# A change to a kernel

A Trainium2 kernel in Tile. Each change is traced through the code before it is run; then its result is given, and at the end why.

## The inputs

From the reference program:

~~~python
D_MODEL = 1024
BATCH = 1
SEQ = 512
DEPTH = 2
MLA_HEADS = 8
QK_NOPE_DIM = 64
QK_ROPE_DIM = 32
V_HEAD_DIM = 64
Q_LORA_RANK = 384
KV_LORA_RANK = 256
ROPE_THETA = 10000.0
Q_BLOCK = 128
MLA_WIDTH = MLA_HEADS * V_HEAD_DIM
POOL_WINDOWS = (2, 4, 8, 16)
POOL_GROUP_DIM = 64
POOL_WIDTH = len(POOL_WINDOWS) * POOL_GROUP_DIM
SG_HEADS = 4
SG_HEAD_DIM = 64
SG_WIDTH = SG_HEADS * SG_HEAD_DIM
SG_CHUNK = 128
D_MIX = MLA_WIDTH + POOL_WIDTH + SG_WIDTH
IN_COLS = Q_LORA_RANK + KV_LORA_RANK + QK_ROPE_DIM + POOL_WIDTH + 2 * SG_WIDTH
D_FF = -(-(8 * D_MODEL) // (3 * 256)) * 256
EPS = 1e-6
GRID_W = 64
CTX_LEN = 256
N_EVEN = (DEPTH + 1) // 2
N_ODD = DEPTH // 2
H_A = 4
DK_A = 128
DV_A = 128
H_B = 4
DK_B = 64
DV_B = 128
CONV_W = 3
CHUNK = 32
MIX_W = H_A * DV_A + H_B * DV_B
N_HEADS_C = 8
N_KV_C = 2
GROUP_C = N_HEADS_C // N_KV_C
HEAD_DIM = 128
AXIS_DIM = HEAD_DIM // 2
D_QKV_C = (N_HEADS_C + 2 * N_KV_C) * HEAD_DIM
D_FF_2 = ((8 * D_MODEL // 3 + 255) // 256) * 256
def setup_inputs(seed=0):
    out = dict(first_inputs(seed))
    for name, value in second_inputs(seed + 1).items():
        if name != "x":
            out[name + "_2"] = value
    return out
def setup_inputs(seed=0):
    import zlib
    import numpy as np
    out = dict(_drawn_inputs(seed))
    spreads = {}
    factors = {'q_norm': 8.0,
     'kv_norm': 6.834,
     'norm_g_2': 2.742,
     'hgrn_lb_2': 4.798,
     'ab_out_g_2': 8.0,
     'attn_qk_g_2': 8.0}
    for name, (base, spread) in spreads.items():
        noise = np.random.default_rng([zlib.crc32(name.encode()), seed]).standard_normal(out[name].shape)
        drawn = base * np.exp(spread * noise) if base else spread * noise
        out[name] = __import__('jax').numpy.asarray(drawn.astype(out[name].dtype))
    for name, factor in factors.items():
        out[name] = (out[name] * factor).astype(out[name].dtype)
    return out
~~~

## The kernel

This version passes the check below. Parts that the changes do not touch are left out, as marked.

~~~python
from contextlib import ExitStack
import numpy as np
import concourse.bass as bass
import concourse.tile as tile
from concourse import mybir
F32 = mybir.dt.float32
F32R = mybir.dt.float32r
I32 = mybir.dt.int32
AF = mybir.ActivationFunctionType
ALU = mybir.AluOpType
AX = mybir.AxisListType
PSUM = bass.MemoryType.PSUM
P = 128
S = 512
SC = 256
T2 = S + SC
KD = 8
NF = 22
# ... lines 19 to 25 stand in the diff
    kt = w.shape[0] // P
    wz = np.concatenate([w, np.zeros((w.shape[0], 1), w.dtype)], axis=1)
    out = []
    for c in cols:
        b = wz[:, np.asarray(c)].reshape(kt, P, -1).transpose(1, 0, 2)
        out.append(b.reshape(-1))
    return out
def _rng(a, n=P):
    return list(range(a, a + n))
def _down(w):
    out, f = [], 0
    for g in GROUPS:
        b = w[f * P:(f + g) * P].reshape(g, P, KD, P)
        for d in range(0, KD, 2):
            out.append(b[:, :, d:d + 2].transpose(1, 2, 0, 3).reshape(-1))
# ... lines 41 to 43 left out
class _Units:
    def __init__(self, src):
        self.src, self.at, self.parts = src, 0, []
    def add(self, key, arrs):
        for n, b in enumerate(arrs):
            OFF[(self.src, key, n)] = self.at
            self.at += b.size
            self.parts.append(b.reshape(-1))
    def array(self):
        return np.concatenate(self.parts)
def _ffn(w, l, wg, wu, wd):
# ... lines 55 to 58 left out
    for n, grp in enumerate(GROUPS):
        for _ in range(grp):
# ... lines 61 to 63 left out
def _pack_first(i):
# ... lines 65 to 67 left out
    w = _Units("w1")
    for l in range(2):
        wi = i["w_in"][l]
        t1, t2 = _rng(640, 16), _rng(656, 16)
        w.add(("kv", l), _units(wi, [_rng(384), _rng(512)]))
# ... lines 73 to 79 left out
        for h in range(8):
            b = h * 96
            hc.append(_rng(b, 64) + _rng(b + 64, 16) + _rng(b + 80, 16) + _rng(b + 80, 16) + _rng(b + 64, 16))
# ... lines 83 to 88 left out
        w.add(("sgv", l), list(wi[:, 1184:1440].reshape(2, 4, P, 256).transpose(0, 2, 1, 3)))
        w.add(("o", l), _units(i["w_o"][l], [_rng(d * P) for d in range(8)]))
        _ffn(w, l, i["w_gate"][l], i["w_up"][l], i["w_down"][l])
    a["w1"] = w.array()
# ... lines 93 to 105 left out
    v.append(_cols(i["final_norm"]))
# ... lines 107 to 109 left out
V1 = dict(mix=0, q=8, kv=11, pool=13, sg=15, ffn=17)
NV1 = 25
def _pack_second(i):
# ... lines 113 to 150 left out
    a["vec2"] = np.concatenate(v, axis=1)
    return a
V2 = dict(c=0, adab=16, ng=112, conv=176, gb=188, lb=189, og=213, qk=221)
NV2 = 223
def _constants():
# ... lines 156 to 165 left out
    for j in range(2):
        rows = np.zeros((P, S), np.float32)
        for k in range(2):
            wdw = (2, 4, 8, 16)[2 * j + k]
            lo = np.clip(t - wdw // 2, 0, S)
            hi = np.clip(t + wdw - wdw // 2, 0, S)
            rows[64 * k:64 * k + 64] = 1.0 / (hi - lo).astype(np.float32)
        cnt.append(rows)
    m = np.arange(P)
    same = (m[:, None] // 32) == (m[None, :] // 32)
# ... lines 176 to 199 left out
class Body:
    def __init__(self, tc, ctx, ap):
# ... lines 202 to 204 left out
        pool = lambda name, bufs=1, **k: ctx.enter_context(tc.tile_pool(name=name, bufs=bufs, **k))
        self.pc = pool("const")
        self.pw = pool("weights")
        self.cst = self.pc.tile([P, 132], F32, tag="cst", name="cst")
        nc.sync.dma_start(self.cst, ap["cst"])
        self.ident = self.cst[:, 0:P]
# ... lines 211 to 214 left out
        self.vec2 = self.pc.tile([P, NV2], F32, tag="vec2", name="vec2")
        nc.sync.dma_start(self.vec2, ap["vec2"])
        self.epsc = self.pc.tile([P, 1], F32, tag="epsc", name="epsc")
        nc.vector.memset(self.epsc, EPS)
        self.ada = [self.pc.tile([P, 48, 2], F32, tag=f"ada{l}", name=f"ada{l}") for l in range(2)]
        self.mod = [[self.pc.tile([P, 8, 2], F32, tag=f"mod{l}{j}", name=f"mod{l}{j}") for j in range(4)] for l in range(2)]
    def nm(self, s):
        self.n += 1
        return f"{s}_{self.n}"
# ... lines 224 to 230 stand in the diff
        nc.scalar.activation(hi[:, :n], raw[:, :n], AF.Copy)
        nc.vector.tensor_tensor(lo[:, :n], raw[:, :n], hi[:, :n].bitcast(F32), ALU.subtract)
        return hi, lo
    def mm(self, out, ah, al, bh, bl, start, stop):
        t = self.nc.tensor
        t.matmul(out, ah, bh, start=start, stop=False, skip_group_check=True)
        t.matmul(out, ah, bl, start=False, stop=False, skip_group_check=True)
        t.matmul(out, al, bh, start=False, stop=stop, skip_group_check=True)
    def split(self, hi, lo, src):
        nc = self.nc
        nc.scalar.activation(hi, src, AF.Copy)
        nc.vector.tensor_tensor(lo, src, hi.bitcast(F32), ALU.subtract)
    def split_scaled(self, hi, lo, src, col):
        nc = self.nc
        nc.scalar.activation(hi, src, AF.Copy, scale=col)
        nc.vector.scalar_tensor_tensor(lo, src, col, hi.bitcast(F32), ALU.mult, ALU.subtract)
    def banks(self, n, pairs=0):
        es = ExitStack()
        self.ps = es.enter_context(self.tc.tile_pool(name=self.nm("psum"), bufs=1, space=PSUM, reuse_waits="tile"))
        self.nb, self.np2 = n, pairs
        return es
    def aux(self):
        return self.ps.tile([P, 512], F32, tag="b", bufs=self.nb, name=self.nm("b"))
    def pair(self):
        return self.ps.tile([P, 2, 512], F32, tag="p", bufs=self.np2, name=self.nm("p"))
    def mmtile(self):
        return Banks(self.aux(), self.aux())
    def rstd(self, out, v):
        nc = self.nc
        nc.scalar.activation(out, v, AF.Ln)
        nc.scalar.activation(out, out, AF.Exp, scale=-0.5)
    def load_x(self):
        for k in range(KD):
            self.nc.sync.dma_start(self.x[k], self.ap["xT"][k * P:(k + 1) * P, :])
    def feed1(self, k, gcol, h, sq, acc):
        nc = self.nc
        xs = self.x[k]
        if k == 0:
            nc.scalar.activation(acc, xs, AF.Square)
        else:
            t = sq.tile([P, S], F32, tag="sq", bufs=2, name=self.nm("sq"))
            nc.scalar.activation(t, xs, AF.Square)
            nc.gpsimd.tensor_tensor(acc, acc, t, ALU.add)
        if h is not None:
            self.split_scaled(h[k][0], h[k][1], xs, self.vec1[:, gcol + k:gcol + k + 1])
    def stats1(self, pool, acc):
        nc = self.nc
        ps = self.aux()
        nc.tensor.matmul(ps, self.ones, acc, start=True, stop=True)
        v = pool.tile([P, S], F32, tag="v1", bufs=1, name=self.nm("v1"))
        r = pool.tile([P, S], F32, tag="r1", bufs=1, name=self.nm("r1"))
        nc.vector.tensor_scalar(v, ps, 1.0 / 1024, EPS, ALU.mult, ALU.add)
        self.rstd(r, v)
        return v, r
    def rope_table(self, pool):
        nc = self.nc
        pt = pool
        bt = self.bt
        hp = slice(64, P)
        pi = pt.tile([P, S], I32, tag="pi", name="pi")
        a = pt.tile([P, S], F32, tag="pa", name="pa")
        k = pt.tile([P, S], F32, tag="pk", name="pk")
        u = pt.tile([P, S], F32, tag="pu", name="pu")
# ... lines 294 to 310 left out
    def mixer1(self, l, h, acc):
        nc, tc = self.nc, self.tc
        vb = l * NV1
        es = ExitStack()
        p = es.enter_context(tc.tile_pool(name=f"mix{l}", bufs=1, reuse_waits="tile"))
        T = lambda tag, bufs=1, shape=(P, S), dt=F32: p.tile(list(shape), dt, tag=tag, bufs=bufs, name=self.nm(tag))
        R = lambda tag, bufs=1, shape=(P, S): T(tag, bufs, shape, F32R)
# ... lines 318 to 325 stand in the diff
            for t in range(4):
                nc.tensor.matmul(ps[:, 2 * t:2 * t + 2], src[0:1, t * P:(t + 1) * P], self.ones[0:1, 0:2],
                                 start=(t == 0), stop=(t == 3), skip_group_check=True)
            nc.vector.tensor_copy(dst, ps[:, 0:8:2])
        def project(key, u):
            ps = self.aux()
            wh, wl = self.wload("w1", (key, l), u)
            for k in range(KD):
# ... lines 334 to 342 stand in the diff
                hl.append((hi, lo))
                q = X()
                nc.scalar.activation(q, ps, AF.Square)
                if a is not None:
                    nc.gpsimd.tensor_tensor(q, q, a, ALU.add)
                a = q
            return hl, a
        def lora_norm(name, a, n):
            pst = self.aux()
            nc.tensor.matmul(pst, self.ones, a, start=True, stop=True)
            rr = T(f"{name}r")
            nc.vector.scalar_tensor_tensor(rr, pst, 1.0 / n, v1, ALU.mult, ALU.add)
# ... lines 355 to 361 stand in the diff
        kr, kr2 = X(), X()
        nc.vector.tensor_tensor(kr[64:96], ps[64:96], tr[64:96], ALU.mult)
        nc.vector.tensor_tensor(kr2[64:96], ps[96:128], tr[96:128], ALU.mult)
# ... lines 365 to 371 stand in the diff
        column(rc[:, 4:8], r)
        wv = self.wload("w1", ("uv", l))
        vh, vl = R("vh", 1, (P, 4, S)), R("vl", 1, (P, 4, S))
        for t in range(4):
            ps = self.aux()
            ts = slice(t * P, (t + 1) * P)
            for k in range(2):
# ... lines 379 to 385 stand in the diff
            self.wkq = wk
            ps = self.aux()
            for k in range(2):
                c = slice(k * P, k * P + P)
                self.mm(ps, wk[0][:, c], wk[1][:, c], ckv[k][0], ckv[k][1], k == 0, k == 1)
            for hh in range(2):
                kh, kl = R("kTh", 3), R("kTl", 3)
                for o in (64, 96):
                    nc.sync.dma_start(kh[o:o + 32].bitcast(F32), krh[64:96].bitcast(F32))
                    nc.sync.dma_start(kl[o:o + 32].bitcast(F32), krl[64:96].bitcast(F32))
                kt = X()[0:64]
                q = slice(64 * hh, 64 * hh + 64)
                nc.vector.tensor_tensor(kt, ps[q], rkv[q], ALU.mult)
                self.split(kh[0:64], kl[0:64], kt)
                kT[2 * j + hh] = (kh, kl)
        def qprep(h_):
            wq = self.wkq
            ps = self.aux()
            for k in range(3):
                o = 256 + (h_ % 2) * 384 + k * P
                c = slice(o, o + P)
                self.mm(ps, wq[0][:, c], wq[1][:, c], cq[k][0], cq[k][1], k == 0, k == 2)
            qt = X()
            nc.vector.tensor_tensor(qt, ps, tq, ALU.mult)
# ... lines 410 to 442 stand in the diff
            dps = []
            for j in range(2):
                ps = project("pool", j)
                z, s2, s4, d = X(W), X(W), X(W), X()
                nc.vector.memset(z[:, 0:8], 0.0)
                nc.vector.memset(z[:, 8 + S:], 0.0)
                nc.vector.tensor_tensor(z[:, 8:8 + S], ps, r, ALU.mult)
                nc.sync.dma_start(d, self.ap["cnt"][:, j * S:(j + 1) * S])
                g = nc.gpsimd
                g.tensor_tensor(s2[:, 1:W], z[:, 0:W - 1], z[:, 1:W], ALU.add)
                g.tensor_tensor(s4[:, 2:W - 1], s2[:, 1:W - 2], s2[:, 3:W], ALU.add)
                if j == 1:
                    g.tensor_tensor(s2[:, 4:W - 3], s4[:, 2:W - 5], s4[:, 6:W - 1], ALU.add)
                    g.tensor_tensor(s4[64:P, 8:W - 8], s2[64:P, 4:W - 12], s2[64:P, 12:W - 4], ALU.add)
                g.tensor_tensor(d[0:64], s2[0:64, 8:8 + S], d[0:64], ALU.mult)
                g.tensor_tensor(d[64:P], s4[64:P, 8:8 + S], d[64:P], ALU.mult)
                g.tensor_tensor(d, d, z[:, 8:8 + S], ALU.subtract)
                dps.append(d)
            return sm, dps
        def pooling_out(sm, dps):
            for j in range(2):
                ps = self.aux()
                nc.tensor.matmul(ps, sm[:, j * P:(j + 1) * P], dps[j], start=True, stop=True)
                self.split_scaled(h[4 + j][0], h[4 + j][1], ps, vcol("pool", j))
        def gating():
            us = []
            for j in range(2):
                ps = project("sgu", j)
                u = X()
                nc.vector.tensor_tensor(u, ps, r, ALU.mult)
                us.append(u)
            ws = [self.wload("w1", ("sgv", l), n) for n in range(2)]
            vt = [X().rearrange("p (t d) -> p t d", d=256) for _ in range(2)]
            for t in range(4):
                ps = self.aux()[:, :256]
                ts = slice(t * P, (t + 1) * P)
                for k in range(KD):
                    wh, wl = ws[k // 4]
                    c = slice((k % 4) * 256, (k % 4) * 256 + 256)
                    self.mm(ps, h[k][0][:, ts], h[k][1][:, ts], wh[:, c], wl[:, c], k == 0, k == KD - 1)
                nc.scalar.activation(vt[t // 2][:, t % 2, :], ps, AF.Gelu_apprx_tanh, scale=rc[:, 4 + t:5 + t])
            for u in us:
                nc.scalar.activation(u, u, AF.Gelu_apprx_tanh)
            vr = T("sgr", 1, (P, 16))
            for t in range(2):
                q = X()
                nc.gpsimd.tensor_tensor(q.rearrange("p (t d) -> p t d", d=256), vt[t], vt[t], ALU.mult)
                nc.vector.tensor_reduce(vr[:, 8 * t:8 * t + 8], q.rearrange("p (g d) -> p g d", d=64), AX.X, ALU.add)
            nc.vector.tensor_scalar(vr, vr, 1.0 / 64, EPS, ALU.mult, ALU.add)
            self.rstd(vr, vr)
            for t in range(2):
                v = vt[t].rearrange("p t (g d) -> p (t g) d", d=64)
                nc.vector.tensor_tensor(v, v, vr[:, 8 * t:8 * t + 8].unsqueeze(2).to_broadcast([P, 8, 64]), ALU.mult)
            return us, vt
        def gating_out(us, vt):
            sm = T("wsp", 1, (P, 4 * P))
            nc.sync.dma_start(sm, self.ap["sm1"][:, l * 768 + 256:(l + 1) * 768])
            bs = T("bs", 1, (P, 2, P))
            for g in range(4):
                o = (l * 4 + g) * P
                nc.sync.dma_start(bs[64 * (g % 2):64 * (g % 2) + 64, g // 2, :],
                                  self.ap["bs"][:, o:o + P].partition_broadcast(64).rearrange("q o s -> q (o s)"))
            for j in range(2):
                ps = self.aux()
                for g in (2 * j, 2 * j + 1):
                    o = 64 * (g % 2)
                    for c in range(4):
                        nc.tensor.matmul(ps[o:o + 64, c * P:(c + 1) * P], vt[c // 2][:, c % 2, g * 64:(g + 1) * 64],
                                         sm[:, g * P:(g + 1) * P], start=(c == 0), stop=(c == 3), skip_group_check=True)
                m = X()
                nc.vector.scalar_tensor_tensor(m.rearrange("p (c q) -> p c q", c=4), ps.rearrange("p (c q) -> p c q", c=4),
                                               vcol("sg", j), bs[:, j, :].unsqueeze(1).to_broadcast([P, 4, P]),
                                               ALU.mult, ALU.add)
# ... lines 516 to 573 stand in the diff
                    wh, wl = self.wload("w1", ("d", l, gi), d // 2, 2 * g * P)
                for k in range(g):
# ... lines 576 to 583 stand in the diff
        eb = ExitStack()
        pb = eb.enter_context(tc.tile_pool(name="blk1", bufs=1, side="right"))
        self.x = [pb.tile([P, S], F32, tag=f"x{k}", name=f"x{k}") for k in range(KD)]
        self.bt = pb.tile([P, S], F32, tag="bt", name="bt")
        acc = pb.tile([P, S], F32, tag="acc", name="acc")
        ea = ExitStack()
        pa = ea.enter_context(tc.tile_pool(name="ha", bufs=1))
        ha = [(pa.tile([P, S], F32R, tag=f"hah{k}", name=f"hah{k}"), pa.tile([P, S], F32R, tag=f"hal{k}", name=f"hal{k}"))
              for k in range(KD)]
        es = ExitStack()
        p0 = es.enter_context(tc.tile_pool(name="start", bufs=1))
        for k in range(KD):
            nc.sync.dma_start(self.x[k], self.ap["xT"][k * P:(k + 1) * P, :])
            self.feed1(k, V1["mix"], ha, p0, acc)
# ... lines 598 to 600 left out
        for l in range(2):
            vb = l * NV1
            mix = self.mixer1(l, ha, acc)
            ef = ExitStack()
            pf = ef.enter_context(tc.tile_pool(name=f"ffn{l}", bufs=1, reuse_waits="tile", side="right"))
            hb = [(pf.tile([P, S], F32R, tag=f"hbh{k}", name=f"hbh{k}"), pf.tile([P, S], F32R, tag=f"hbl{k}", name=f"hbl{k}"))
                  for k in range(KD)]
            self.out1(l, mix, lambda k: self.feed1(k, vb + V1["ffn"], hb, pf, acc))
            if l == 0:
                feed = lambda k: self.feed1(k, NV1 + V1["mix"], ha, pf, acc)
            else:
                ea.close()
                self.second_begin()
                feed = lambda k: self.feed1(k, 0, None, pf, acc)
            self.ffn1(pf, hb, acc, feed, l)
            if l == 0:
                ef.close()
        self.second(pf, acc, ef, eb, eps)
    def ada_setup(self, p):
# ... lines 620 to 646 stand in the diff
        for n, m in ((0, 1), (1, 2), (2, 4), (3, 5)):
            o = V2["ng"] + (l * 4 + n) * 8
            g = self.vec2[:, o:o + 8].unsqueeze(2).to_broadcast([P, 8, 2])
            src = a[:, m * 8:m * 8 + 8, :]
            if n in (0, 2):
                nc.vector.scalar_tensor_tensor(self.mod[l][n], src, 1.0, g, ALU.add, ALU.mult)
            else:
                nc.vector.tensor_tensor(self.mod[l][n], src, g, ALU.mult)
    def shift2(self, l, m):
        sh = self.ada[l][:, m * 8:m * 8 + 8, :]
        self.split(self.hh[:, :, SC:SC + 2], self.hl[:, :, SC:SC + 2], sh)
    def feed2(self, k, xs, l, n, acc, tmp=None):
        nc = self.nc
        for s, x in xs.items():
            o, w, ho = ((SC, S, SC + 2), (0, SC, 0))[s]
            if k == 0:
                nc.scalar.activation(acc[:, o:o + w], x, AF.Square)
            else:
                t = (tmp or self.T)()
                nc.scalar.activation(t[:, :w], x, AF.Square)
                nc.gpsimd.tensor_tensor(acc[:, o:o + w], acc[:, o:o + w], t[:, :w], ALU.add)
            self.split_scaled(self.hh[:, k, ho:ho + w], self.hl[:, k, ho:ho + w], x, self.mod[l][n][:, k, s:s + 1])
    def stats2(self, acc, o, w, div=1024):
        nc = self.nc
        for a in range(o, o + w, 256):
            ps = self.aux()
            nc.tensor.matmul(ps[:, :256], self.ones, acc[:, a:a + 256], start=True, stop=True)
            nc.scalar.activation(acc[:, a:a + 256], ps[:, :256], AF.Ln, scale=1.0 / div, bias=self.epsc)
        nc.scalar.activation(acc[:, o:o + w], acc[:, o:o + w], AF.Exp, scale=-0.5)
    SEG = ((0, SC + 2), (SC + 2, S))
    SEGL = ((SC, SC + 2), (2 * SC + 2, SC))
    def proj2(self, seg, key, u=0):
        nc = self.nc
        ps = self.mmtile()
        wh, wl = self.wload("w2", key, u)
        self.mm2(ps, wh, wl, 0, [(self.hh[:, k, :], self.hl[:, k, :]) for k in range(KD)], seg)
        return ps
    def mm2(self, ps, wh, wl, off, xs, seg):
        t = self.nc.tensor
        n = len(xs)
        for k, (xh, xl) in enumerate(xs):
            s = slice(off + k * P, off + (k + 1) * P)
            for w, x, st, en in ((wh, xh, k == 0, False), (wh, xl, False, False), (wl, xh, False, k == n - 1)):
                for b, (o, w_) in enumerate(seg):
                    t.matmul(ps[:, b, :w_], w[:, s], x[:, o:o + w_], start=st, stop=en, skip_group_check=True)
    def T(self, dt=F32):
        return self.ar.tile([P, self.width], dt, tag="t", bufs=self.nslots, name=self.nm("t"))
    def small(self, n):
        return self.ar.tile([P, n], F32, tag=f"small{n}", bufs=6, name=self.nm("sml"))
    def scaled(self, out, ps, r, bias=True):
# ... lines 697 to 707 left out
    def tokens(self, out, src, eng):
        nc = self.nc
        for a, n in ((0, 2), (2, 4)):
            pt = self.aux()
            for t in range(n):
                nc.tensor.transpose(pt[:, t * P:(t + 1) * P], src[:, (a + t) * P:(a + t + 1) * P], self.ident)
            o = out[:, a:a + n, :]
            v = pt[:, :n * P].rearrange("p (t e) -> p t e", e=P)
# ... lines 716 to 719 left out
    def mixer_ab(self, r):
        nc = self.nc
        T = self.T
        c2 = lambda n, k: self.vec2[:, V2[n] + k:V2[n] + k + 1]
        lbv = self.vec2[:, V2["lb"]:V2["lb"] + 24].rearrange("p (d n h) -> p d n h", d=2, n=3)
# ... lines 725 to 737 left out
        ps = self.proj2(self.SEG, "bg")
# ... lines 739 to 751 left out
        nc.scalar.activation(ab, ab, AF.Exp, scale=-1.0)
        nc.scalar.activation(ab, ab, AF.Ln, bias=self.ones[G, 0:1])
# ... lines 754 to 794 left out
        nc.scalar.activation(em, em, AF.Exp, scale=-1.0)
# ... lines 796 to 803 left out
        pt = self.aux()
# ... lines 805 to 833 left out
        def hgrn_in(h):
# ... lines 835 to 855 left out
            for d in range(2):
# ... lines 857 to 862 left out
                mid, last = ((15, 31), (16, 0))[d]
# ... lines 864 to 882 left out
                kt = T()[:, :T2].rearrange("p (t e) -> p t e", e=P)
# ... lines 884 to 888 left out
        def hgrn_core(h, v, res):
# ... lines 890 to 894 left out
            for d in range(2):
                q, k, kt, al = res[d]
                m = amask[d][:, :T2].rearrange("p (t e) -> p t e", e=P)
                for a, n in ((0, 2), (2, 4)):
                    ps = self.aux()
                    for t in range(n):
                        c = slice((a + t) * P, (a + t + 1) * P)
                        nc.tensor.matmul(ps[:, t * P:(t + 1) * P], k[:, c], q[:, c], start=(t == 0), stop=(t == n - 1),
                                         skip_group_check=True)
# ... lines 904 to 907 left out
            R = [None, None]
            po = [None, None]
            for i in range(6):
                for d in range(2):
                    q, k, kt, al = res[d]
# ... lines 913 to 959 left out
        def mlstm_pair(j):
            kt = T()[:, :T2].rearrange("p (t e) -> p t e", e=P)
# ... lines 962 to 974 left out
        def mlstm_head(h, kt, qw, dec):
            j, hh = h // 2, h % 2
# ... lines 977 to 1004 left out
            po = [None, None]
# ... lines 1006 to 1050 left out
        def finish(h, o):
            sq = T()[:, :T2].rearrange("p (t e) -> p t e", e=P)
# ... lines 1053 to 1058 left out
            hi, lo = T(F32R), T(F32R)
            for a, n in ((0, 2), (2, 4)):
                pt = self.aux()
# ... lines 1062 to 1069 left out
        mix = []
        for h in range(4):
            gate(h)
            if h % 2 == 0:
                pr = mlstm_pair(h // 2)
# ... lines 1075 to 1109 left out
    def out2(self, key, mix, seg, o, w, acc):
        nc = self.nc
        ys = []
        for d in range(KD):
            ps = self.mmtile()
            wh, wl = self.wload("w2", key, d)
# ... lines 1116 to 1124 left out
    def ffn2(self, l, r, seg, lat, acc):
# ... lines 1126 to 1136 left out
        fi = 0
        for gi, g in enumerate(GROUPS):
            hid = []
            for f in range(g):
# ... lines 1141 to 1153 left out
                hi, lo = self.T(F32R), self.T(F32R)
# ... lines 1155 to 1161 left out
            for d in range(0, KD, 2):
                wh, wl = self.wload("w2", ("d", l, gi), d // 2, 2 * g * P)
# ... lines 1164 to 1178 left out
    def mixer_c(self, r):
        nc = self.nc
        T = self.T
# ... lines 1182 to 1186 left out
        def headnorm(z, zb, w, n):
            sq = T()
# ... lines 1189 to 1203 left out
        ks = []
        for n in range(2):
# ... lines 1206 to 1210 left out
            hi, lo = tile_(f"kh{n}", T2, 1, F32R), tile_(f"kl{n}", T2, 1, F32R)
            self.split(hi, lo, z)
            ks.append((hi, lo))
        vs = []
        for n in range(2):
# ... lines 1216 to 1218 left out
            hi, lo = tile_(f"vh{n}", T2, 1, F32R), tile_(f"vl{n}", T2, 1, F32R)
            for a, m in ((0, 2), (2, 4)):
                pt = self.aux()
                for t in range(m):
                    nc.tensor.transpose(pt[:, t * P:(t + 1) * P], z[:, (a + t) * P:(a + t + 1) * P], self.ident)
                c = slice(a * P, (a + m) * P)
                self.split(hi[:, c], lo[:, c], pt[:, :m * P])
            vs.append((hi, lo))
        qs = []
        for h in range(8):
            ps = self.proj2(self.SEGL, "cq", h)
# ... lines 1230 to 1237 left out
            hi, lo = T(F32R), T(F32R)
            self.split(hi, lo, z)
            qs.append((hi, lo))
        scale = float(P ** -0.5)
        mix = []
        for h in range(8):
            (kh, kl), (vh, vl), (qh, ql) = ks[h // 4], vs[h // 4], qs[h]
            po = self.aux()
            for qp in range(2):
                pth, ptl = tile_("pth", 6 * 256, 2, F32R), tile_("ptl", 6 * 256, 2, F32R)
                pth, ptl = (x.rearrange("p (k q) -> p k q", q=256) for x in (pth, ptl))
                for q in range(2):
                    pss = self.pair()
                    s = slice((2 * qp + q) * P, (2 * qp + q + 1) * P)
                    for x, y, st, en in ((qh, kh, True, False), (qh, kl, False, False), (ql, kh, False, True)):
                        for b in range(2):
                            nc.tensor.matmul(pss[:, b, :384], x[:, s], y[:, b * 384:(b + 1) * 384], start=st, stop=en,
                                             skip_group_check=True)
                    sc = self.small(4)
                    nc.vector.tensor_reduce(sc[:, 0:1], pss[:, :, :384], AX.XY, ALU.max, negate=True)
                    nc.vector.tensor_scalar(sc[:, 0:1], sc[:, 0:1], scale, None, ALU.mult)
                    pr = tile_("z", T2, 3)
                    nc.scalar.activation(pr.rearrange("p (b k) -> p b k", b=2), pss[:, :, :384], AF.Exp, bias=sc[:, 0:1],
                                         scale=scale, accum_out=sc[:, 1:2])
                    nc.vector.reciprocal(sc[:, 2:3], sc[:, 1:2])
                    nc.vector.tensor_scalar(pr, pr, sc[:, 2:3], None, ALU.mult)
                    for a in (0, 3):
                        pt = self.aux()
                        for k in range(3):
                            nc.tensor.transpose(pt[:, k * P:(k + 1) * P], pr[:, (a + k) * P:(a + k + 1) * P], self.ident)
                        c = slice(q * P, (q + 1) * P)
                        self.split(pth[:, a:a + 3, c], ptl[:, a:a + 3, c], pt[:, :384].rearrange("p (k q) -> p k q", k=3))
                s = slice(qp * 256, qp * 256 + 256)
                for k in range(6):
                    c = slice(k * P, (k + 1) * P)
                    self.mm(po[:, s], vh[:, c], vl[:, c], pth[:, k, :], ptl[:, k, :], k == 0 and qp == 0, k == 5)
            hc = slice(SC + 2, T2 + 2)
            self.split(self.hh[:, h, hc], self.hl[:, h, hc], po)
            mix.append((self.hh[:, h, :], self.hl[:, h, :]))
        return mix
    def arena(self, name, slots, width=780):
        es = ExitStack()
        self.ar = es.enter_context(self.tc.tile_pool(name=name, bufs=1, reuse_waits="tile"))
# ... lines 1281 to 1283 left out
    def second_begin(self):
        nc, tc = self.nc, self.tc
        self.e2 = ExitStack()
        pb = self.e2.enter_context(tc.tile_pool(name="blk2", bufs=1, reuse_waits="tile"))
        self.dr = self.e2.enter_context(tc.tile_pool(name="dram", bufs=1, space=bass.MemoryType.DRAM))
# ... lines 1289 to 1294 stand in the diff
        for k in range(KD):
            c = p.tile([P, SC], F32, tag="cx", bufs=2, name=self.nm("cx"))
            nc.sync.dma_start(c, self.ap["ctxT"][k * P:(k + 1) * P, :])
            self.feed2(k, {1: c}, 0, 0, self.accs[0], lambda: p.tile([P, SC], F32, tag="cs", bufs=1, name=self.nm("cs")))
        self.shift2(0, 0)
        self.stats2(self.accs[0], 0, SC)
        es.close()
    def second(self, pf, acc, ef, eb, eps):
# ... lines 1303 to 1305 left out
        for i in range(4):
            t = self.dr.tile([KD, P, T2], F32, tag=f"xd{i}", name=f"xd{i}")
            spill.append((lambda k, t=t: t[k, :, SC:], lambda k, t=t: t[k, :, :SC]))
# ... lines 1309 to 1313 left out
        v, r = self.stats1(pf, acc)
        for k in range(KD):
# ... lines 1316 to 1318 left out
            self.feed2(k, {0: xs}, 0, 0, n0, lambda: pf.tile([P, S], F32, tag="sq", bufs=2, name=self.nm("sq")))
# ... lines 1320 to 1327 left out
        mix = self.mixer_ab(n0)
        y = self.out2("abo", mix, self.SEGM, 0, T2, na)
        self.post(y, na, self.mod[0][1], spill[0], spill[1], lambda k, xs: self.feed2(k, xs, 0, 2, n0))
        self.shift2(0, 3)
        norms(2)
# ... lines 1333 to 1338 stand in the diff
        norms(2)
        ea.close()
        eps.close()
        eps = self.banks(4, 2)
        ea = self.arena("mixc", 20, S)
        mix = self.mixer_c(n0)
        y = self.out2("co", mix, ((SC + 2, SC), (2 * SC + 2, SC)), SC, S, na)
# ... lines 1346 to 1364 left out
def kernel(**inputs):
    import concourse.bacc as bacc
    from concourse.bass_utils import run_bass_kernel_spmd
    arrays = pack(inputs)
    nc = bacc.Bacc("TRN2", target_bir_lowering=False, num_devices=1)
# ... lines 1370 to 1376 stand in the diff
~~~

## The check

Each version is built for the chip and then run in the instruction-level simulator with its race detector on. The run must end, and the outputs must be finite and agree with the reference within bounds. A version can fail by a data race, a semaphore race, a deadlock, NaN or inf, wrong values, a read of memory that it has not written, or a refusal by the build. The simulator fills memory that was never written with NaN and refuses most reads of bytes that still belong to an earlier tile. Tile gives a tile its slot at its first write; tiles of one tag take their slots in the order in which the code first writes them, while other ready work may be reordered; a deadlock over slots is found when the kernel is built.

## Change 1, to the kernel above

~~~diff
--- before.py
+++ after.py
@@ -19,7 +19,8 @@
 EPS = 1e-6
 WU = 1024
 GROUPS = [4, 4, 4, 4, 4, 2]
-XS = 9
+XS = 14
+RAW = 3
 def _cols(v):
     return np.ascontiguousarray(v.reshape(-1, P).T)
 def _units(w, cols):
@@ -224,7 +225,7 @@
     def wload(self, src, key, u=0, n=WU):
         nc = self.nc
         off = OFF[(src, key, u)]
-        raw = self.pw.tile([P, WU], F32, tag="raw", bufs=3, name=self.nm("raw"))
+        raw = self.pw.tile([P, WU], F32, tag="raw", bufs=RAW, name=self.nm("raw"))
         hi = self.pw.tile([P, WU], F32R, tag="whi", bufs=2, name=self.nm("whi"))
         lo = self.pw.tile([P, WU], F32R, tag="wlo", bufs=2, name=self.nm("wlo"))
         nc.sync.dma_start(raw[:, :n], self.ap[src][off:off + P * n].rearrange("(p n) -> p n", p=P))
@@ -318,8 +319,6 @@
         W = S + 16
         X = lambda n=S, dt=F32: p.tile([P, W], dt, tag="t", bufs=XS, name=self.nm("t"))[:, :n]
         vcol = lambda n, j: self.vec1[:, vb + V1[n] + j:vb + V1[n] + j + 1]
-        v1, r = self.stats1(p, acc)
-        nc.vector.tensor_scalar(v1, v1, EPS, None, ALU.mult)
         rc = T("rc", 1, (P, 8))
         def column(dst, src):
             ps = self.aux()
@@ -334,9 +333,9 @@
                 s = slice(k * P, (k + 1) * P)
                 self.mm(ps, wh[:, s], wl[:, s], h[k][0], h[k][1], k == 0, k == KD - 1)
             return ps
-        def lora(name, n):
-            hl, a = [], None
-            for j in range(n // P):
+        def lora(name, n, upto=None, hl=(), a=None):
+            hl = list(hl)
+            for j in range(len(hl), upto or n // P):
                 ps = project(name, j)
                 hi, lo = R(f"{name}h{j}"), R(f"{name}l{j}")
                 self.split_scaled(hi, lo, ps, vcol(name, j))
@@ -355,7 +354,8 @@
             self.rstd(rr, rr)
             return rr
         ckv, skv = lora("kv", 256)
-        rkv = lora_norm("kv", skv, 256)
+        v1, r = self.stats1(p, acc)
+        nc.vector.tensor_scalar(v1, v1, EPS, None, ALU.mult)
         ps = project("kr", 0)
         tr = X()
         nc.vector.tensor_tensor(tr, self.bt, r, ALU.mult)
@@ -365,7 +365,9 @@
         nc.vector.tensor_tensor(kr[64:96], kr[64:96], kr2[64:96], ALU.add)
         krh, krl = T("krh", 1, (P, S), F32R), T("krl", 1, (P, S), F32R)
         self.split(krh[64:96], krl[64:96], kr[64:96])
-        cq, sq = lora("q", 384)
+        cq, sq = lora("q", 384, 2)
+        rkv = lora_norm("kv", skv, 256)
+        cq, sq = lora("q", 384, 3, cq, sq)
         tq = lora_norm("q", sq, 384)
         nc.vector.scalar_tensor_tensor(tq, self.bt, float(96 ** -0.5), tq, ALU.mult, ALU.mult)
         column(rc[:, 0:4], rkv)
@@ -379,7 +381,6 @@
                 c = slice(k * S, (k + 1) * S)
                 self.mm(ps, ckv[k][0][:, ts], ckv[k][1][:, ts], wv[0][:, c], wv[1][:, c], k == 0, k == 1)
             self.split_scaled(vh[:, t, :], vl[:, t, :], ps, rc[:, t:t + 1])
-        mixm = [(R(f"mh{j}"), R(f"ml{j}")) for j in range(4)]
         kT, qT = {}, {}
         def kprep(j):
             wk = self.wload("w1", ("kq", l), j)
@@ -410,33 +411,44 @@
             qh, ql = R("qh", 2), R("ql", 2)
             self.split(qh, ql, qt)
             qT[h_] = (qh, ql)
-        def attend(h_):
+        def attend(h_, qp, po):
             j, hh = h_ // 2, h_ % 2
-            (qh, ql), kt = qT.pop(h_), kT.pop(h_)
-            po = self.aux()
-            for qp in range(2):
-                pth, ptl = R("pth", 2, (P, 4, 256)), R("ptl", 2, (P, 4, 256))
-                for q in range(2):
-                    pss = self.aux()
-                    s = slice((2 * qp + q) * P, (2 * qp + q + 1) * P)
-                    self.mm(pss, qh[:, s], ql[:, s], kt[0], kt[1], True, True)
-                    sc = T("smx", 6, (P, 4))
-                    nc.vector.tensor_reduce(sc[:, 0:1], pss, AX.X, ALU.max, negate=True)
-                    pr = X()
-                    nc.scalar.activation(pr, pss, AF.Exp, bias=sc[:, 0:1], accum_out=sc[:, 1:2])
-                    nc.vector.reciprocal(sc[:, 2:3], sc[:, 1:2])
-                    nc.vector.tensor_scalar(pr, pr, sc[:, 2:3], None, ALU.mult)
-                    pt = self.aux()
-                    for k in range(4):
-                        nc.tensor.transpose(pt[:, k * P:(k + 1) * P], pr[:, k * P:(k + 1) * P], self.ident)
-                    s = slice(q * P, (q + 1) * P)
-                    self.split(pth[:, :, s], ptl[:, :, s], pt.rearrange("p (k q) -> p k q", k=4))
-                s = slice(qp * 256, qp * 256 + 256)
-                c = slice(j * P, (j + 1) * P)
+            if qp == 0:
+                if 0 < h_ < 7:
+                    if h_ % 2 == 1:
+                        kprep(j + 1)
+                    qprep(h_ + 1)
+            (qh, ql), kt = qT[h_], kT[h_]
+            prs = []
+            for q in range(2):
+                pss = self.aux()
+                s = slice((2 * qp + q) * P, (2 * qp + q + 1) * P)
+                self.mm(pss, qh[:, s], ql[:, s], kt[0], kt[1], True, True)
+                sc = T("smx", 6, (P, 4))
+                nc.vector.tensor_reduce(sc[:, 0:1], pss, AX.X, ALU.max, negate=True)
+                pr = X()
+                nc.scalar.activation(pr, pss, AF.Exp, bias=sc[:, 0:1], accum_out=sc[:, 1:2])
+                nc.vector.reciprocal(sc[:, 2:3], sc[:, 1:2])
+                nc.vector.tensor_scalar(pr, pr, sc[:, 2:3], None, ALU.mult)
+                prs.append(pr)
+            yield
+            pth, ptl = R("pth", 2, (P, 4, 256)), R("ptl", 2, (P, 4, 256))
+            for q, pr in enumerate(prs):
+                pt = self.aux()
                 for k in range(4):
-                    self.mm(po[:, s], vh[:, k, c], vl[:, k, c], pth[:, k, :], ptl[:, k, :], k == 0 and qp == 0, k == 3)
-            o = slice(64 * hh, 64 * hh + 64)
-            self.split(mixm[j][0][o], mixm[j][1][o], po[o])
+                    nc.tensor.transpose(pt[:, k * P:(k + 1) * P], pr[:, k * P:(k + 1) * P], self.ident)
+                s = slice(q * P, (q + 1) * P)
+                self.split(pth[:, :, s], ptl[:, :, s], pt.rearrange("p (k q) -> p k q", k=4))
+            yield
+            if qp == 0:
+                po[h_] = self.aux()
+            s = slice(qp * 256, qp * 256 + 256)
+            c = slice(j * P, (j + 1) * P)
+            for k in range(4):
+                self.mm(po[h_][:, s], vh[:, k, c], vl[:, k, c], pth[:, k, :], ptl[:, k, :], k == 0 and qp == 0, k == 3)
+            if qp == 1:
+                o = slice(64 * hh, 64 * hh + 64)
+                self.split(h[j][0][o], h[j][1][o], po.pop(h_)[o])
         def pooling():
             sm = T("wp", 1, (P, 2 * P))
             nc.sync.dma_start(sm, self.ap["sm1"][:, l * 768:l * 768 + 256])
@@ -516,58 +528,68 @@
                 nc.gpsimd.tensor_tensor(m, m, us[j], ALU.mult)
                 self.split(h[6 + j][0], h[6 + j][1], m)
         kprep(0)
+        pl = pooling()
         qprep(0)
-        pl = gt = None
-        for n in range(8):
-            if n % 2 == 1 and n < 7:
-                kprep(n // 2 + 1)
-            if n < 7:
-                qprep(n + 1)
-            attend(n)
-            if n == 0:
-                pl = pooling()
-            if n == 2:
-                gt = gating()
-                pooling_out(*pl)
-                gating_out(*gt)
+        qprep(1)
+        gt = gating()
+        po = {}
+        fill = iter([lambda: pooling_out(*pl), lambda: gating_out(*gt)])
+        live = []
+        for n in range(16 + 2):
+            if n < 16:
+                live.append(attend(n // 2, n % 2, po))
+            for g in reversed(live[-3:]):
+                next(g, None)
+            if n > 1:
+                next(fill, int)()
+            if l == 1:
+                self.ada_step(0)
         es.close()
-        return mixm + h[4:]
+        return h
     def out1(self, l, mix, feed):
         nc = self.nc
-        for d in range(KD):
-            ps = self.aux()
-            wh, wl = self.wload("w1", ("o", l), d)
-            for n, k in enumerate((4, 5, 6, 7, 0, 1, 2, 3)):
-                s = slice(k * P, (k + 1) * P)
-                self.mm(ps, wh[:, s], wl[:, s], mix[k][0], mix[k][1], n == 0, n == KD - 1)
-            nc.vector.tensor_tensor(self.x[d], self.x[d], ps, ALU.add)
-            feed(d)
+        for d in range(0, KD, 2):
+            ps = [self.aux(), self.aux()]
+            ws = [self.wload("w1", ("o", l), d + i) for i in range(2)]
+            for ks in ((4, 5, 6, 7, 0, 1, 2), (3,)):
+                for i in range(2):
+                    for k in ks:
+                        s = slice(k * P, (k + 1) * P)
+                        self.mm(ps[i], ws[i][0][:, s], ws[i][1][:, s], mix[k][0], mix[k][1], k == 4, k == 3)
+            for i in range(2):
+                nc.vector.tensor_tensor(self.x[d + i], self.x[d + i], ps[i], ALU.add)
+                feed(d + i)
     def ffn1(self, p, h, acc, feed, l):
         nc = self.nc
-        v1, r = self.stats1(p, acc)
         T = lambda tag, bufs: p.tile([P, S], F32, tag=tag, bufs=bufs, name=self.nm(tag))
-        fi = 0
+        R = lambda tag: p.tile([P, S], F32R, tag=tag, bufs=8, name=self.nm(tag))
+        hid = []
+        r = None
+        def unit(f):
+            nonlocal r
+            ps = [self.aux(), self.aux()]
+            for i in range(2):
+                wh, wl = self.wload("w1", ("f", l, f), i)
+                for k in range(KD):
+                    s = slice(k * P, (k + 1) * P)
+                    self.mm(ps[i], wh[:, s], wl[:, s], h[k][0], h[k][1], k == 0, k == KD - 1)
+            if f == 0:
+                r = self.stats1(p, acc)[1]
+            a, b = T("fa", 2), T("fb", 2)
+            nc.vector.tensor_tensor(a, ps[0], r, ALU.mult)
+            nc.scalar.activation(a, a, AF.Silu)
+            nc.vector.tensor_tensor(b, ps[1], r, ALU.mult)
+            nc.vector.tensor_tensor(b, a, b, ALU.mult)
+            hi, lo = R("hidh"), R("hidl")
+            self.split(hi, lo, b)
+            hid.append((hi, lo))
+            self.ada_step(l, 2)
+        f = 0
         for gi, g in enumerate(GROUPS):
-            hid = []
-            for f in range(g):
-                ps = [self.aux(), self.aux()]
-                for i in range(2):
-                    wh, wl = self.wload("w1", ("f", l, fi), i)
-                    for k in range(KD):
-                        s = slice(k * P, (k + 1) * P)
-                        self.mm(ps[i], wh[:, s], wl[:, s], h[k][0], h[k][1], k == 0, k == KD - 1)
-                fi += 1
-                a, b = T("fa", 2), T("fb", 2)
-                nc.vector.tensor_tensor(a, ps[0], r, ALU.mult)
-                nc.scalar.activation(a, a, AF.Silu)
-                nc.vector.tensor_tensor(b, ps[1], r, ALU.mult)
-                nc.vector.tensor_tensor(b, a, b, ALU.mult)
-                hi = p.tile([P, S], F32R, tag="hidh", bufs=8, name=self.nm("hidh"))
-                lo = p.tile([P, S], F32R, tag="hidl", bufs=8, name=self.nm("hidl"))
-                self.split(hi, lo, b)
-                hid.append((hi, lo))
-            if l == 0:
-                self.ada_part(p, gi // 3, gi % 3)
+            last = gi == len(GROUPS) - 1
+            while len(hid) < g + (not last):
+                unit(f)
+                f += 1
             for d in range(KD):
                 ps = self.aux()
                 if d % 2 == 0:
@@ -576,8 +598,9 @@
                     s = slice(((d % 2) * g + k) * P, ((d % 2) * g + k + 1) * P)
                     self.mm(ps, wh[:, s], wl[:, s], hid[k][0], hid[k][1], k == 0, k == g - 1)
                 nc.vector.tensor_tensor(self.x[d], self.x[d], ps, ALU.add)
-                if gi == len(GROUPS) - 1:
+                if last:
                     feed(d)
+            del hid[:g]
     def run(self):
         nc, tc = self.nc, self.tc
         eps = self.banks(8)
@@ -620,27 +643,36 @@
         nc = self.nc
         self.sc = self.pc.tile([P, 8, 32], F32, tag="adasc", name="adasc")
         nc.vector.memset(self.sc, 0.0)
+        self.adag = [self.ada_steps(l) for l in range(2)]
         nc.scalar.activation(self.sc[:, :, 0:2], self.vec2[:, 0:16].rearrange("p (k s) -> p k s", s=2), AF.Silu)
-    def ada_part(self, p, l, q):
-        nc = self.nc
-        ps = self.aux()
-        for k in range(KD):
-            raw = p.tile([P, 2048], F32, tag="adaw", bufs=2, name=self.nm("adaw"))
-            nc.sync.dma_start(raw, self.ap["ada"][(l * 8 + k) * P:(l * 8 + k + 1) * P, q * 2048:(q + 1) * 2048])
-            for j in range(4):
-                nc.tensor.matmul(ps[32 * j:32 * j + 32, :], self.sc[:, k, :], raw[:, j * 512:(j + 1) * 512],
-                                 start=(k == 0), stop=(k == KD - 1), skip_group_check=True)
-        row = p.tile([P, 512], F32, tag="adar", bufs=1, name=self.nm("adar"))
-        nc.vector.tensor_copy(row, ps)
-        pt = self.aux()
-        for i in range(4):
-            nc.tensor.transpose(pt[:, i * P:(i + 1) * P], row[:, i * P:(i + 1) * P], self.ident)
-        ptv = pt.rearrange("p (i j s) -> p j i s", i=4, j=4)
-        dst = self.ada[l][:, 16 * q:16 * q + 16, :].rearrange("p (j i) s -> p j i s", i=4)
-        b0 = V2["adab"] + 48 * l + 16 * q
-        bias = self.vec2[:, b0:b0 + 16].rearrange("p (j i) -> p j i", i=4)
-        for s in range(2):
-            nc.vector.tensor_tensor(dst[:, :, :, s], ptv[:, :, :, s], bias, ALU.add)
+    def ada_steps(self, l):
+        nc = self.nc
+        for q in range(6):
+            ps = self.aux()
+            for k in range(KD):
+                raw = self.pw.tile([P, WU], F32, tag="raw", bufs=RAW, name=self.nm("raw"))
+                nc.sync.dma_start(raw, self.ap["ada"][(l * 8 + k) * P:(l * 8 + k + 1) * P, q * WU:(q + 1) * WU])
+                for j in range(2):
+                    nc.tensor.matmul(ps[32 * j:32 * j + 32, :], self.sc[:, k, :], raw[:, j * 512:(j + 1) * 512],
+                                     start=(k == 0), stop=(k == KD - 1), skip_group_check=True)
+                if k < KD - 1:
+                    yield
+            row = self.pw.tile([P, WU], F32, tag="raw", bufs=RAW, name=self.nm("raw"))[0:64, :512]
+            nc.vector.tensor_copy(row, ps[0:64])
+            yield
+            pt = self.aux()
+            for i in range(4):
+                nc.tensor.transpose(pt[:, i * 64:(i + 1) * 64], row[:, i * P:(i + 1) * P], self.ident[0:64, 0:64])
+            ptv = pt[:, 0:256].rearrange("p (i j s) -> p j i s", i=4, j=2)
+            dst = self.ada[l][:, 8 * q:8 * q + 8, :].rearrange("p (j i) s -> p j i s", i=4)
+            b0 = V2["adab"] + 48 * l + 8 * q
+            bias = self.vec2[:, b0:b0 + 8].rearrange("p (j i) -> p j i", i=4)
+            for s in range(2):
+                nc.vector.tensor_tensor(dst[:, :, :, s], ptv[:, :, :, s], bias, ALU.add)
+            yield
+    def ada_step(self, l, n=1):
+        for _ in range(n):
+            next(self.adag[l], None)
     def ada_fold(self, l):
         nc = self.nc
         a = self.ada[l]
@@ -1289,6 +1321,7 @@
         self.hh = pb.tile([P, KD, T2 + 2], F32R, tag="hh", name="hh")
         self.hl = pb.tile([P, KD, T2 + 2], F32R, tag="hl", name="hl")
         self.accs = [pb.tile([P, T2], F32, tag=f"acc{i}", name=f"acc2{i}") for i in range(2)]
+        self.ada_step(0, 99)
         self.ada_fold(0)
         es = ExitStack()
         p = es.enter_context(tc.tile_pool(name="ctx0", bufs=1, reuse_waits="tile"))
@@ -1333,6 +1366,7 @@
         ea.close()
         ea = self.arena("ffn20", 36)
         y = self.ffn2(0, n0, self.SEG, False, na)
+        self.ada_step(1, 99)
         self.ada_fold(1)
         self.post(y, na, self.mod[0][3], spill[1], spill[2][:1], lambda k, xs: self.feed2(k, xs, 1, 0, n0))
         self.shift2(1, 0)
@@ -1370,7 +1404,7 @@
     ap = {n: nc.dram_tensor(n, a.shape, mybir.dt.from_np(a.dtype), kind="ExternalInput").ap()
           for n, a in arrays.items()}
     out = nc.dram_tensor(OUT[0], OUT[1], F32, kind="ExternalOutput").ap()
-    with tile.TileContext(nc, schedule_with_timeline_sim=True) as tc:
+    with tile.TileContext(nc) as tc:
         body(tc, ap, out)
     r = run_bass_kernel_spmd(nc, [arrays], core_ids=[0])
     return np.ascontiguousarray(r.results[0][OUT[0]].T).reshape(1, S, 1024)
~~~

### Trace

1. The hunks, in order.
- Constants: `XS` 9→14, new `RAW = 3`; `wload` uses `RAW`.
- `mixer1`: `stats1` moves behind `lora("kv", 256)`; `lora` gains `upto, hl, a`; `lora_norm("kv")` moves between two `lora("q")` calls; `mixm` goes and attention writes `h[0..3]`.
- `attend` becomes a three-stage generator per (head, half); tags `t`, `pth`, `kTh`, `qh`, PSUM `b`.
- Driver loop reordered; `ada_step(0)` in layer 1.
- `out1` handles two columns at a time; `ffn1` runs one unit ahead (`hidh`/`hidl`, 8 slots).
- `ada_part` becomes generators using `raw` and `b`; drains before each `ada_fold`.
- `TileContext(nc)` loses the timeline option.

2. Is any name read before it exists? `lora("kv")` uses only `project`, `split_scaled` and squares, not `v1`. `lora_norm` closes over `v1`, and its first call stands after `v1, r = self.stats1(p, acc)`. `tr` uses `r` after that line. `lora("q", 384, 2)` runs j = 0, 1; the second call starts with `len(hl)` = 2 and `upto` 3, so j = 2 only, and adds its square to `sq`. All three squares reach `lora_norm("q", sq, 384)`. Closed.

3. Does writing `h[0..3]` destroy an operand? Reads of `h` are in `project` and in the `sgv` products. All of `kv, kr, q, pool, sgu, sgv` are written before the loop; `kprep` and `qprep` read `ckv` and `cq`. The first overwrite, `pooling_out` at n=2 or the split of head 0 at n=3, follows every read, and Tile tracks the WAR. `out1` then reads `mix = h`: index 0..3 attention, 4..7 pooling and gating, as with the old `mixm + h[4:]`. Head 2j writes partitions 0:64 of `h[j]`, head 2j+1 writes 64:128. Full tiles.

4. The generator schedule. n=0: unit 0 stage 1. n=1: unit 1 stage 1, unit 0 stage 2. n=2: unit 2 stage 1, unit 1 stage 2, unit 0 stage 3, which makes `po[0]`. n=3: unit 1 stage 3 finishes and pops it. n=16: units 15 (stage 2), 14 (stage 3), 13 exhausted with `None`. n=17: unit 15 stage 3. All 16 complete. `po` with `start` only at qp=0, k=0 clears bank bits; the other half finds clear bits and overwrites, as the Trainium skill's PSUM page describes, and each later `mm` accumulates.

5. Do `kTh` (3) and `qh` (2) suffice? At n=2 (h=1) `kprep(1)` makes kT 2 and 3. Head 0's last score read was at n=1, so kT 1, 2, 3 are live: three. `qprep(2)` takes head 0's query slot. At h=3 and h=5 the same holds; `qprep(7)` comes at h=6, head 7's keys at h=5. `pth`: stage 2 of n-1 allocates while n-2's copy awaits stage 3: two of two. `smx`: each tile dies in its stage.

6. Tag `t`, 14 slots: two `dps`, two `us`, two `vt`, then up to four `pr`, plus one `qt` or `kt`: 11. `gating_out` adds `m`. During gating, temporaries raise six to seven. Fits.

7. `whi`/`wlo` have two slots, and `self.wkq` from `kprep(0)` is now held over `pooling()`, to be read by `qprep(0)` and `qprep(1)`. Is that a deadlock? `pool` 0 takes the other slot; its matmuls finish it; `pool` 1 takes the freed slot, since slots come from a free pool rather than by fixed rotation. After `qprep(1)` the key weights are free, so `gating`'s two simultaneous `sgv` loads fit. Between `kprep(1)` at n=2 and `qprep(3)` at n=4 there is no `wload`; `ada_step` uses only `raw`. `out1` holds two weight pairs, exactly two. Program order itself is a feasible allocation, and per-tag first-write order keeps it so under reordering.

8. Ada counts. Each q takes 7 + 1 + 1 = 9 steps, 54 per layer. Layer 0's FFN gives 22 × 2 = 44; layer 1's mixer gives 18: 62, so layer 0 is complete before `ada_fold(0)`. `adag[1]` gets 44 = 4×9 + 8, stopping right after `row` is copied. Does it hold a PSUM tile across `eps.close()`? No: `ps` was read by `tensor_copy` before that yield, and `pt = self.aux()` runs later on the pool then current. `row` lives in `raw`, in the persistent `pw`, leaving two of three slots for the second block's loads until `ada_step(1, 99)`. Those rotate in two slots. The drain's remaining 10 steps finish before `ada_fold(1)`.

9. Ada indices. Output rows 32j..32j+31 for j = 0, 1 are separate quadrants, so each `start` clears only its own bits. `row` is [64, 512]; each transpose gives [128, 64] at column 64i, so column 64i+32j+s matches `(i j s)` with s=32. Element j·512+i·128+p goes to chunk 4j+i of `(j i)`. Bias offset `8*q` matches. `q*WU` ends at 6144 = 48×128. `ident[0:64, 0:64]` matches the 64-row operand. Only rows 0:64 of `ps` are read, all written.

10. PSUM `b`, 8 slots. In the loop: two scores, two transposes, at most about two `po`, one ada, and the products of `kprep`, `qprep` and the fills: fits by release. In `unit`: two products, one stats bank, one ada. The drain in the second block opens `ps` then `pt` one after another.

11. `ffn1`. gi=0 runs five units, consumes four and deletes them; each next group adds four; after gi=4, 21 units. The last group has g=2 and one left, so one unit runs: 22. At most five live of eight. `r` is set at f=0 before use. `out1` starts at k=4, stops at k=3, and both columns see all eight. `wh` for the down product loads on even d.

12. Space: `t` grows by 5 × 2112 = 10560 bytes; `mixm` releases 16 × 1024 = 16384. The FFN pool loses `adaw` and `adar`. Net shrink.

13. Forecast: no fault on the printed lines. The riskiest access is the late transpose of `row`, held in `raw` over the second block; the copy before the yield and the free-pool slots close it. A pass is expected, with some doubt over held slots.

Verdict before the run: it passes the check (chance of passing: 82 in 100).

### Result

The version passed the check.

## Why change 1 passed

A near version deadlocked:

~~~text
DeadlockException: Deadlock detected!
Tile kTh_155_934 (needed by I-936, InstDMACopy from kernel.py::395) is waiting for a slot of tag 'kTh' of pool 'mix0' (bufs=3); all of that tag's slots are held by kTh_152_924, kTh_76_513, kTh_79_523.
Tile kTl_156_935 (needed by I-937, InstDMACopy from kernel.py::396) is waiting for a slot of tag 'kTl' of pool 'mix0' (bufs=3); all of that tag's slots are held by kTl_153_925, kTl_77_514, kTl_80_524.
Tile whi_117_714 (needed by I-717, InstActivation from kernel.py::232) is waiting for a slot of tag 'whi' of pool 'weights' (bufs=2); all of that tag's slots are held by whi_114_708, whi_73_501.
[cut]
~~~

From that version to this one:

~~~diff
--- before.py
+++ after.py
@@ -415,5 +415,5 @@
             j, hh = h_ // 2, h_ % 2
             if qp == 0:
-                if h_ < 7:
+                if 0 < h_ < 7:
                     if h_ % 2 == 1:
                         kprep(j + 1)
@@ -531,4 +531,5 @@
         pl = pooling()
         qprep(0)
+        qprep(1)
         gt = gating()
         po = {}
~~~

The riskiest place is tag `whi`/`wlo`, with `bufs=2`. `kprep(0)` stores its key/query weights in `self.wkq`, and both `qprep(0)` and `qprep(1)` read them. `gating()` then takes two `sgv` pairs together, because each product over `k` reads `ws[0]` and `ws[1]`. Both slots must be free by then. The line that ensures this is `qprep(1)` placed before `gt = gating()`; `0 < h_ < 7` only stops a second call.

In the near version `qprep(1)` ran inside `attend(0, 0, po)`, after gating. Its message shows `whi_117` waiting while `whi_114` and `whi_73` hold both slots. Numbering by `nm` puts `whi_73` just before `kTh_76` and `kTh_79`, so it is `kprep(0)`'s; `whi_114` and `whi_117` stand three names apart with no `b` tile between, as in `mixer1` only the two `sgv` loads do. `qprep(1)` could not overtake gating, since its matmuls come after gating's in code order and the kernel's `tc.manual_schedule` fixes PE's order. The waiting `kTh_155` and `kTl_156` likely follow: they are `kprep(1)`'s second tiles and need head 0's keys released.

The deciding rule, a slot taken at the first write and held to its last reader, comes from the check's statement and the message; that `qprep(1)` stays behind gating comes from PE's written order under `tc.manual_schedule`. Nothing reached a chip.

The trace in hindsight. Step 7 decided it: it saw the key weights held over `pooling()` and released after `qprep(1)`, "so `gating`'s two simultaneous `sgv` loads fit". The recounts agree: 54 ada steps per layer against 62 and 44, three key tiles live in three slots at n=2, 22 FFN units with at most five live, 10560 bytes added against 16384 released. Step 10's "at most about two `po`" is an estimate; in code order one is live. Step 8's slot count for the second block rests partly on left-out lines. Step 13 named `row` in `raw` as the riskiest access, while the near run shows the held weights were. The pass settles the doubt over held slots for this build.

To carry over. When calls are reordered around a weight tile that a later call reads through an attribute, count that tag's slots at each block in between that needs several at once, up to the last reader.
